# A change to a kernel

A Trainium2 kernel in raw Bass. Each change is traced through the code before it is run; then its result is given, and at the end why.

## The inputs

From the reference program:

~~~python
D_MODEL = 1024
BATCH = 1
SEQ = 256
DEPTH = 1
CHUNK = 64
MIX_WIDTH = D_MODEL
ATT_WIDTH = D_MODEL // 2
HD = 64
N_Q = ATT_WIDTH // HD
N_KV = 2
GROUP = N_Q // N_KV
ML_WIDTH = MIX_WIDTH - ATT_WIDTH
ML_H = 4
ML_D = ML_WIDTH // ML_H
CONV_W = 4
ROPE_THETA = 10000.0
ATT_Q_W = N_Q * HD
ATT_KV_W = N_KV * HD
IN_SIZES = (ATT_Q_W, ATT_KV_W, ATT_KV_W, ML_WIDTH, ML_WIDTH, ML_WIDTH, ML_WIDTH, ML_H, ML_H)
IN_WIDTH = ATT_Q_W + 2 * ATT_KV_W + 4 * ML_WIDTH + 2 * ML_H
N_MEM = 256
MEM_HEADS = 4
MEM_HD = D_MODEL // MEM_HEADS
N_EXPERTS = 32
TOP_K = 4
D_FF = D_MODEL
SWIGLU_LIMIT = 7.0
SWIGLU_ALPHA = 1.702
MOE_BLOCK = 256
DEEPNORM_ALPHA = (2.0 * DEPTH) ** 0.25
DEEPNORM_BETA = (8.0 * DEPTH) ** -0.25
LN_EPS = 1e-5
kernel_name = 'hybrid_swa_mlstm_moe_encoder_layer'
_drawn_inputs = setup_inputs
def setup_inputs(seed: int = 0) -> dict:
    key = jax.random.key(seed)
    ks = iter(jax.random.split(key, 32))
    nrm = lambda shape: jax.random.normal(next(ks), shape, jnp.float32)
    L = DEPTH
    beta = DEEPNORM_BETA
    col_scale = np.concatenate([
        np.ones(ATT_Q_W + ATT_KV_W), np.full(ATT_KV_W, beta),
        np.ones(2 * ML_WIDTH), np.full(ML_WIDTH, beta), np.ones(ML_WIDTH + 2 * ML_H)]).astype(np.float32)
    return {
        'x': nrm((BATCH, SEQ, D_MODEL)),
        'mem': nrm((BATCH, N_MEM, D_MODEL)),
        'w_in': nrm((L, D_MODEL, IN_WIDTH)) * (D_MODEL ** -0.5) * jnp.asarray(col_scale),
        'conv_w': nrm((L, CONV_W, 2 * ML_WIDTH)) * (CONV_W ** -0.5),
        'conv_b': 0.02 * nrm((L, 2 * ML_WIDTH)),
        'attn_sinks': 0.5 * nrm((L, N_Q)),
        'b_igate': 0.1 * nrm((L, ML_H)),
        'b_fgate': jnp.linspace(3.0, 6.0, ML_H)[None, :] + 0.1 * nrm((L, ML_H)),
        'mlstm_norm_w': 1.0 + 0.02 * nrm((L, ML_WIDTH)),
        'w_out': nrm((L, MIX_WIDTH, D_MODEL)) * (MIX_WIDTH ** -0.5) * beta,
        'ln1_g': 1.0 + 0.02 * nrm((L, D_MODEL)),
        'ln1_b': 0.02 * nrm((L, D_MODEL)),
        'w_cq': nrm((L, D_MODEL, D_MODEL)) * (D_MODEL ** -0.5),
        'w_ck': nrm((L, D_MODEL, D_MODEL)) * (D_MODEL ** -0.5),
        'w_cv': nrm((L, D_MODEL, D_MODEL)) * (D_MODEL ** -0.5) * beta,
        'w_co': nrm((L, D_MODEL, D_MODEL)) * (D_MODEL ** -0.5) * beta,
        'ln2_g': 1.0 + 0.02 * nrm((L, D_MODEL)),
        'ln2_b': 0.02 * nrm((L, D_MODEL)),
        'w_router': nrm((L, D_MODEL, N_EXPERTS)) * (D_MODEL ** -0.5),
        'b_router': 0.01 * nrm((L, N_EXPERTS)),
        'w_gu': nrm((L, N_EXPERTS, D_MODEL, 2 * D_FF)) * (D_MODEL ** -0.5) * beta,
        'b_gu': 0.02 * nrm((L, N_EXPERTS, 2 * D_FF)),
        'w_down': nrm((L, N_EXPERTS, D_FF, D_MODEL)) * (D_FF ** -0.5) * beta,
        'b_down': 0.02 * nrm((L, N_EXPERTS, D_MODEL)),
        'ln3_g': 1.0 + 0.02 * nrm((L, D_MODEL)),
        'ln3_b': 0.02 * nrm((L, D_MODEL)),
    }
def setup_inputs(seed=0):
    import zlib
    import numpy as np
    out = dict(_drawn_inputs(seed))
    spreads = {}
    factors = {'conv_b': 8.0,
     'attn_sinks': 56.068,
     'b_igate': 64.0,
     'mlstm_norm_w': 23.522,
     'b_router': 7.414,
     'b_gu': 8.0,
     'b_down': 6.277,
     'ln3_g': 8.03,
     'ln3_b': 7.986}
    for name, (base, spread) in spreads.items():
        noise = np.random.default_rng([zlib.crc32(name.encode()), seed]).standard_normal(out[name].shape)
        drawn = base * np.exp(spread * noise) if base else spread * noise
        out[name] = __import__('jax').numpy.asarray(drawn.astype(out[name].dtype))
    for name, factor in factors.items():
        out[name] = (out[name] * factor).astype(out[name].dtype)
    return out
~~~

## The kernel

This version passes the check below. Parts that the changes do not touch are left out, as marked.

~~~python
from contextlib import ExitStack
import concourse.bass as bass
from concourse import mybir
F32 = mybir.dt.float32
BF16 = mybir.dt.bfloat16
I32 = mybir.dt.int32
U32 = mybir.dt.uint32
ALU = mybir.AluOpType
ACT = mybir.ActivationFunctionType
AX_X = mybir.AxisListType.X
P = 128
D = 1024
SEQ = 256
TT = SEQ // P
KT = D // P
CHUNK = 64
NCHUNK = SEQ // CHUNK
HD = 64
N_Q = 8
N_KV = 2
GROUP = N_Q // N_KV
ML_W = 512
ML_H = 4
CONV_W = 4
N_MEM = 256
MEM_H = 4
MEM_HD = D // MEM_H
N_EXP = 32
TOP_K = 4
D_FF = 1024
LIMIT = 7.0
SWIGLU_ALPHA = 1.702
DEEPNORM_ALPHA = 2.0 ** 0.25
LN_EPS = 1e-5
BIG = 1.0e30
C_AQ, C_AK, C_AV, C_MQ, C_MK, C_MV, C_MO, C_GATE = 0, 512, 640, 768, 1280, 1792, 2304, 2816
SLOTS = 32
GROUPS = P // SLOTS
Q = D // GROUPS
MAX_PASSES = N_EXP + (SEQ * TOP_K) // (SLOTS + 1)
EXP_CHUNKS = 6
UNROLL = 2
LOOPS = N_EXP // UNROLL
SLOT = 4096
RING = 12
FRONT_SLOTS = 6
PIECES = ["mq", "mk", "mo", "mv", "akav", "aq", "ck0", "ck1", "wo0", "wo1", "cv0", "cv1", "cq0", "cq1", "co0", "co1"]
RING_ORDER = [6, 7, 4, 5, 0, 1, 10, 9, 8, 2, 3, 11]
E_TRI, E_ROT, E_COS, E_SIN, E_NEG, E_POS, E_PAR = 0, 128, 256, 512, 768, 896, 1024
E_W = 1024 + 8 + 8 + ML_W
L_ID, L_STRICT, L_IOTA, L_ESTRICT, L_EINCL, L_ROWS, L_W = 0, 128, 256, 320, 352, 384, 640
def front_slot(piece):
    n = PIECES.index(piece)
    return n % FRONT_SLOTS, n // FRONT_SLOTS + 1
def layer_program(nc, x, xT, memT, w_in, conv_p, early, early_par, late, w_out, ln_p, w_cq, w_ck, w_cv, w_co,
                  w_router, b_router, w_gu, b_gu, w_down, b_down, out):
    with ExitStack() as ctx:
        def sb(name, shape, dt=F32):
            return ctx.enter_context(nc.sbuf_tensor(name, shape, dt))
        def sem(name):
            return ctx.enter_context(nc.semaphore(name))
# ... lines 62 to 65 left out
        router_w = sb("router_w", [P, KT, N_EXP])
        brow = sb("brow", [P, N_EXP])
        convp = sb("convp", [P, 8, CONV_W + 1])
        gate_w = sb("gate_w", [P, KT, 8])
        bgu3 = sb("bgu3", [P, 2 * D_FF], BF16)
        sm = sb("sm", [P, 400])
        wk = sb("wk", [P, 3424])
        psum = [ctx.enter_context(nc.psum_tensor(f"bank{i}", [P, 512], F32)) for i in range(8)]
        def slot_words(i):
            return ring[:, i * SLOT:(i + 1) * SLOT]
# ... lines 76 to 83 left out
        xk = S11[:, 0:half].rearrange("p (k t) -> p k t", k=KT)
# ... lines 85 to 92 left out
        av = ebuf[:, 1536:2048].rearrange("p (c d) -> p c d", c=4)
# ... lines 94 to 103 left out
        akT = S7[:, 3080:3080 + CHUNK + SEQ]
# ... lines 105 to 154 left out
        gi = sm[:, 0:16].rearrange("p (t g) -> p t g", t=TT)
        gneg = sm[:, 16:24].rearrange("p (t h) -> p t h", t=TT)
        gln = sm[:, 24:32].rearrange("p (t h) -> p t h", t=TT)
# ... lines 158 to 178 left out
        epsc = sm[:, 298:299]
        slot_landed = [sem(f"slot_landed{i}") for i in range(RING)]
        mixer_done = sem("mixer_done")
        x_landed, xT_landed, memT_landed = sem("x_landed"), sem("xT_landed"), sem("memT_landed")
        early_landed, par_landed, late_landed = sem("early_landed"), sem("par_landed"), sem("late_landed")
        conv_landed, gatew_landed, bgu_landed = sem("conv_landed"), sem("gatew_landed"), sem("bgu_landed")
        router_landed, bdown_landed = sem("router_landed"), sem("bdown_landed")
        ln_landed = [sem(f"ln{i}_landed") for i in range(1, 4)]
        zero_done = sem("zero_done")
        pair_ready = [sem("pair_ready0"), sem("pair_ready1")]
        gates_ready, cum_ready, logf_ready = sem("gates_ready"), sem("cum_ready"), sem("logf_ready")
        exp1, ln1s = sem("exp1"), sem("ln1s")
        diag_ready, crow_ready, mdiag_ready, mrow_ready = sem("diag_ready"), sem("crow_ready"), sem("mdiag_ready"), sem("mrow_ready")
        decay_ready, sraw_ready, wts_ready, num_ready = sem("decay_ready"), sem("sraw_ready"), sem("wts_ready"), sem("num_ready")
# ... lines 193 to 210 left out
        dve_step, act_step, pool_step = sem("dve_step"), sem("act_step"), sem("pool_step")
        stored, final_ready = sem("stored"), sem("final_ready")
        def columns(w, c0, n):
            return w[:, c0:c0 + n].rearrange("(k p) n -> p k n", p=P)
        def slot_view(s, n):
            return slot_words(s)[:, 0:KT * n].rearrange("p (k n) -> p k n", k=KT)
        SOURCE = {"mq": (w_in, C_MQ, 512), "mk": (w_in, C_MK, 512), "mo": (w_in, C_MO, 512), "mv": (w_in, C_MV, 512),
                  "akav": (w_in, C_AK, 256), "aq": (w_in, C_AQ, 512)}
        for nm, w in (("ck", w_ck), ("wo", w_out), ("cv", w_cv), ("cq", w_cq), ("co", w_co)):
            for i in range(2):
                SOURCE[f"{nm}{i}"] = (w, 512 * i, 512)
        gu_rows = w_gu.rearrange("e (c p j) n -> e c p (j n)", p=P, j=2)
        down_rows = w_down.rearrange("e (c g p b) n -> e c p g (b n)", p=P, c=2, b=2)
        front_loads = [len(range(s, len(PIECES), FRONT_SLOTS)) if s < FRONT_SLOTS else 0 for s in range(RING)]
        UNITS = ["mq", "mk", "mo", "mv", "akav", "aq", "rotq", "rotk", "ck0", "ck1", "hmT", "pv", "wo0", "wo1",
                 "cv0", "cv1", "x1T0", "x1T1", "cq0", "cq1", "oT0", "oT1", "co_t0", "co_t1", "x2T0", "x2T1", "logit"]
        PAIR_COUNT = {u: (i % 2, i // 2 + 1) for i, u in enumerate(UNITS)}
        TAKES = {u: {"mq": 4, "mk": 4, "rotk": 1, "logit": 1}.get(u, 2) for u in UNITS}
        taken = {u: sem(f"taken_{u}") for u in UNITS}
        def unit_banks(u):
            p_ = PAIR_COUNT[u][0]
            return psum[2 * p_], psum[2 * p_ + 1]
        def wait_unit(eng, u):
            eng.wait_ge(pair_ready[PAIR_COUNT[u][0]], PAIR_COUNT[u][1])
        def wait_piece_used(eng, piece):
            wait_unit(eng, "co_t1" if piece in ("co0", "co1") else piece)
        def wait_taken(eng, u):
            eng.wait_ge(taken[u], TAKES[u])
        block = ctx.enter_context(nc.Block())
        @block.sync
        def _(sp):
            sp.dma_start(gate_w[:], columns(w_in, C_GATE, 8)).then_inc(gatew_landed, 16)
            sp.dma_start(xk, xT.rearrange("(k p) t -> p k t", p=P)).then_inc(xT_landed, 16)
            for n, piece in enumerate(PIECES):
                if n >= FRONT_SLOTS:
                    wait_piece_used(sp, PIECES[n - FRONT_SLOTS])
                w, c0, width = SOURCE[piece]
                s, _ = front_slot(piece)
                sp.dma_start(slot_view(s, width), columns(w, c0, width)).then_inc(slot_landed[s], 16)
                if n == 3:
                    sp.dma_start(memT_sb, memT.rearrange("(k p) t -> p k t", p=P)).then_inc(memT_landed, 16)
            def load_chunk(e, c, n):
                s = RING_ORDER[n % RING]
                if c < 4:
                    src = gu_rows[e, c] if isinstance(e, int) else gu_rows[bass.ds(e, 1), c].rearrange("o p n -> (o p) n")
                    dst = slot_words(s)
                else:
                    src = down_rows[e, c - 4] if isinstance(e, int) else down_rows[bass.ds(e, 1), c - 4].rearrange("o p g n -> (o p) g n")
                    dst = slot_words(s).rearrange("p (g n) -> p g n", g=2)
                sp.dma_start(dst, src).then_inc(slot_landed[s], 16)
            for n in range(UNROLL * EXP_CHUNKS):
                s = RING_ORDER[n % RING]
                e, c = divmod(n, EXP_CHUNKS)
                if n < RING:
                    if s < FRONT_SLOTS:
                        wait_piece_used(sp, PIECES[max(i for i in range(len(PIECES)) if i % FRONT_SLOTS == s)])
                    elif s < 8:
                        sp.wait_ge(mixer_done, 1)
                    elif s == 8:
                        wait_unit(sp, "oT1")
                    elif s == 9:
                        sp.wait_ge(cpT_ready, MEM_H)
                    elif s == 10:
                        sp.wait_ge(cs_ready, MEM_H)
                    else:
                        wait_unit(sp, "logit")
                load_chunk(e, c, n)
            def load_later(e0, chunks):
                before = [divmod(n + UNROLL * EXP_CHUNKS - RING, EXP_CHUNKS) for n in range(chunks)]
                passes_till = {pu: sp.value_load(cum_i[0:1, bass.ds(e0 + (pu - UNROLL), 1)], min_val=1, max_val=MAX_PASSES)
                               for pu in sorted({pu for pu, _ in before})}
                for n, (pu, pc_) in enumerate(before):
                    sp.wait_ge(chunk_used[pc_], passes_till[pu])
                    sp.nop(nofuse=True)
                    load_chunk(e0 + n // EXP_CHUNKS, n % EXP_CHUNKS, n)
            sp.wait_ge(tables_ready, 1)
            with sp.Fori(1, LOOPS) as it:
                load_later(it * UNROLL, UNROLL * EXP_CHUNKS)
            sp.wait_ge(chunk_used[0], sp.value_load(cum_i[0:1, N_EXP - UNROLL:N_EXP - UNROLL + 1], min_val=1, max_val=MAX_PASSES))
            sp.dma_start(ln3p, ln_p[2:3].to_broadcast([P, 2 * D])).then_inc(ln_landed[2], 16)
            for t in range(TT):
                sp.wait_ge(final_ready, t + 1)
                sp.dma_start(out[t * P:(t + 1) * P, :], res[:, t, :]).then_inc(stored, 16)
            sp.wait_ge(stored, 16 * TT)
        @block.gpsimd
        def _(pool):
            steps_done = [0]
            def link(ins):
                steps_done[0] += 1
                ins.then_inc(pool_step, 1)
                pool.wait_ge(pool_step, steps_done[0])
            nc.gpsimd.memset(av[0:CHUNK, 0, :], 0.0)
            nc.gpsimd.memset(akT[:, 0:CHUNK], 0.0)
            nc.gpsimd.memset(ones[:], 1.0)
            nc.gpsimd.memset(epsc, LN_EPS)
            nc.gpsimd.memset(mv1[:, :, :, P:P + 1], 1.0)
            nc.gpsimd.memset(bgu_raw, 0.0).then_inc(zero_done, 1)
            pool.wait_ge(bgu_landed, 48)
            link(nc.gpsimd.tensor_copy(bgu3[:], bgu_raw))
            link(nc.gpsimd.tensor_tensor(bgu_rest, bgu_raw, bgu3[:], ALU.subtract))
            nc.gpsimd.tensor_copy(bgu3[N_EXP:2 * N_EXP, :], bgu_rest[N_EXP:2 * N_EXP, :])
            low = slice(2 * N_EXP, P)
            link(nc.gpsimd.tensor_copy(bgu3[low, :], bgu_rest[low, :]))
            link(nc.gpsimd.tensor_tensor(bgu_raw[low, :], bgu_rest[low, :], bgu3[low, :], ALU.subtract))
            nc.gpsimd.tensor_copy(bgu3[low, :], bgu_raw[low, :]).then_inc(bgu_split, 1)
        @block.tensor
        def _(pe):
            mm = nc.tensor.matmul
            def open_unit(u):
                i = UNITS.index(u)
                if i > 1:
                    wait_taken(pe, UNITS[i - 2])
                return unit_banks(u)
            def close_unit(u, ins):
                ins.then_inc(pair_ready[PAIR_COUNT[u][0]], 1)
            def landed(piece):
                s, n = front_slot(piece)
                pe.wait_ge(slot_landed[s], 16 * n)
                return slot_view(s, SOURCE[piece][2])
            def project_T(u, rhs):
                banks = open_unit(u)
                w = landed(u)
                for m in range(4):
                    for k in range(KT):
                        ins = mm(banks[m // 2][:, (m % 2) * 256:(m % 2) * 256 + 256], w[:, k, m * P:(m + 1) * P], rhs[:, k, :],
                                 start=k == 0, stop=k == KT - 1)
                    if m == 3:
                        close_unit(u, ins)
                return ins
            def project(u, lhs, order=range(KT), late=None):
                banks = open_unit(u)
                w = landed(u)
                for t in range(TT):
                    for n, k in enumerate(order):
                        if late and t == 0 and n == KT // 2:
                            wait_taken(pe, late)
                        ins = mm(banks[t][:], lhs[:, k, t * P:(t + 1) * P], w[:, k, :], start=n == 0, stop=n == KT - 1)
                close_unit(u, ins)
            pe.wait_ge(xT_landed, 16)
            pe.wait_ge(gatew_landed, 16)
            pe.wait_ge(zero_done, 1)
            for t in range(TT):
                for k in range(KT):
                    ins = mm(psum[4][:, 8 * t:8 * t + 8], xk[:, k, t * P:(t + 1) * P], gate_w[:, k, :], start=k == 0, stop=k == KT - 1)
            ins.then_inc(gates_ready, 1)
            project_T("mq", xk)
            pe.wait_ge(logf_ready, 1)
            pe.wait_ge(early_landed, 16)
            mm(psum[4][:, 16:20], tri, logf[:, 0, :], start=True, stop=True)
            mm(psum[4][:, 20:24], ones[:], logf[:, 0, :], start=True, stop=False)
            mm(psum[4][:, 20:24], tri, logf[:, 1, :], start=False, stop=True).then_inc(cum_ready, 1)
            project_T("mk", xk)
            pe.wait_ge(late_landed, 16)
# ... lines 364 to 366 left out
            def v4(b):
                return psum[b][:].rearrange("p (h s) -> p h s", h=ML_H)
# ... lines 369 to 378 left out
            mm(v4(7), ones[:], diag[:, 1], start=True, stop=False)
            mm(v4(7), ident, pmask4, start=False, stop=True).then_inc(mrow_ready, 1)
            project("mv", xk)
            b0, b1 = open_unit("akav")
            w = landed("akav")
            for k in range(KT):
                mm(b0[:, 0:SEQ], w[:, k, 0:P], xk[:, k, :], start=k == 0, stop=k == KT - 1)
            for t in range(TT):
                for k in range(KT):
                    ins = mm(b1[:, t * P:(t + 1) * P], xk[:, k, t * P:(t + 1) * P], w[:, k, P:2 * P], start=k == 0, stop=k == KT - 1)
            close_unit("akav", ins)
            pe.wait_ge(qk_ready, 2)
            pe.wait_ge(decay_ready, 12)
            for b, (s, t) in enumerate(((0, 0), (0, 1), (1, 1))):
# ... lines 393 to 396 left out
            pe.wait_ge(wts_ready, 3)
            wait_taken(pe, "mv")
            for t in range(TT):
                for h in range(ML_H):
# ... lines 401 to 406 left out
            ins.then_inc(num_ready, 1)
            wait_taken(pe, "aq")
            b = open_unit("rotq")
            for m in range(4):
                ins = mm(b[m // 2][:, (m % 2) * 256:(m % 2) * 256 + 256], rot, aqT[:, m, :], start=True, stop=True)
            close_unit("rotq", ins)
            wait_taken(pe, "akav")
            b = open_unit("rotk")
            close_unit("rotk", mm(b[0][:, 0:SEQ], rot, akT[:, CHUNK:], start=True, stop=True))
            pe.wait_ge(memT_landed, 16)
            project_T("ck0", memT_sb)
            pe.wait_ge(rope_ready, 2)
# ... lines 419 to 455 left out
            def transpose_rows(u, t, done):
                pe.wait_ge(normed, done + t + 1)
                b = open_unit(u)
                for k in range(KT):
                    ins = nc.tensor.transpose(b[k // 4][:, (k % 4) * P:(k % 4) * P + P], res[:, t, k * P:(k + 1) * P], ident)
                close_unit(u, ins)
# ... lines 462 to 503 left out
            def keep_warm(n):
                for _ in range(n):
                    mm(psum[7][:, 0:SEQ], ident, late_c[:, 0:SEQ], start=True, stop=True)
# ... lines 507 to 541 left out
            def strip(bank, g):
                return psum[bank][SLOTS * g:SLOTS * g + SLOTS, :]
            def gather():
                for t in range(TT):
                    for g in range(GROUPS):
                        ins = mm(strip(6, g)[:, 0:Q], hot[:, t, :], res[:, t, Q * g:Q * g + Q],
                                 start=t == 0, stop=t == 1, skip_group_check=True)
                ins.then_inc(gath_done, 1)
            def transpose_gathered():
                for b in range(2):
                    ins = nc.tensor.transpose(psum[5][:, b * P:(b + 1) * P], xrows.rearrange("p (q b) -> p b q", b=2)[:, b, :], ident)
                ins.then_inc(xgT_done, 1)
            def scatter(end=False):
                for t in range(TT):
                    for d in range(2):
                        r = slice(64 * d, 64 * d + 64)
                        ins = mm(psum[2 * t + d][:], scatT[r, t * P:(t + 1) * P], ysb[r, :], start=False, stop=end,
                                 skip_group_check=True)
                        if end:
                            ins.then_inc(scattered, 1)
# ... lines 562 to 572 left out
                def chunk(c):
                    n = u * EXP_CHUNKS + c
                    s = RING_ORDER[n % RING]
                    turn = n // RING + 1
                    pe.wait_ge(slot_landed[s], it * (16 * UNROLL * EXP_CHUNKS // RING) + 16 * (front_loads[s] + turn))
                    return slot_words(s)
# ... lines 579 to 582 left out
                def gate_and_up(cols, g):
                    return cols.rearrange("p (h n) -> p h n", h=2)[:, :, Q * g:Q * g + Q]
                def hidden(g):
                    return strip(4, g).rearrange("p (h n) -> p h n", h=2)
# ... lines 587 to 621 left out
            def all_passes(it, u):
                n_passes = pe.value_load(npass_i[0:1, bass.ds(it * UNROLL + u, 1)], min_val=1, max_val=SEQ // SLOTS)
                with pe.Fori(0, n_passes):
                    expert_pass(it, u)
# ... lines 626 to 635 left out
        def _(act_e):
            steps_done = [0]
            af = nc.scalar.activation
            def link(ins):
                steps_done[0] += 1
                ins.then_inc(act_step, 1)
                act_e.wait_ge(act_step, steps_done[0])
            act_e.dma_start(early_c[:, E_PAR:E_W], early_par.rearrange("(o n) -> o n", o=1).to_broadcast([P, E_W - E_PAR])).then_inc(par_landed, 16)
            act_e.dma_start(early_c[:, 0:E_PAR], early).then_inc(early_landed, 16)
            act_e.dma_start(convp[:], conv_p).then_inc(conv_landed, 16)
            act_e.dma_start(late_c[:], late).then_inc(late_landed, 16)
            act_e.wait_ge(zero_done, 1)
            for i in range(3):
                act_e.dma_start(bgu_raw[N_EXP * i:N_EXP * (i + 1), :], b_gu).then_inc(bgu_landed, 16)
            act_e.dma_start(res[:], x.rearrange("(t p) n -> p t n", p=P)).then_inc(x_landed, 16)
            act_e.dma_start(router_w[:], w_router.rearrange("(k p) n -> p k n", p=P)).then_inc(router_landed, 16)
            act_e.dma_start(brow[:], b_router.rearrange("(o n) -> o n", o=1).to_broadcast([P, N_EXP])).then_inc(router_landed, 16)
            act_e.dma_start(lnp, ln_p[0:1].to_broadcast([P, 2 * D])).then_inc(ln_landed[0], 16)
            act_e.dma_start(bdown, b_down).then_inc(bdown_landed, 16)
            EXP_LN = "natural_log_exp_and_others"
            nc.scalar.preload_act_table_set(EXP_LN)
            act_e.wait_ge(exp1, 1)
            link(af(gneg, gneg, ACT.Exp))
            af(gln, gneg, ACT.Ln, bias=1.0).then_inc(ln1s, 1)
            wait_taken(act_e, "mq")
            af(sigq[:, 0:4], mqT, ACT.Sigmoid).then_inc(sig_ready, 1)
            wait_taken(act_e, "mk")
            af(sigq[:, 4:8], mkT, ACT.Sigmoid).then_inc(sig_ready, 1)
            wait_unit(act_e, "mo")
            for t in range(TT):
                af(sigo[:, t, :], unit_banks("mo")[t][:], ACT.Sigmoid).then_inc(taken["mo"], 1)
            act_e.wait_ge(mrow_ready, 1)
            nc.scalar.preload_act_table_set(EXP_LN)
            for b, s in enumerate((0, 0, 1)):
                for h in range(ML_H):
                    af(decay[:, b, h, :], psum[5 + b][:, h * P:(h + 1) * P], ACT.Exp, bias=csrc[:, s, h:h + 1], scale=-1.0).then_inc(decay_ready, 1)
            act_e.wait_ge(fm_ready, 1)
            af(dmin, fm, ACT.Exp, scale=-1.0).then_inc(dmin_ready, 1)
            wait_unit(act_e, "mv")
            for t in range(TT):
                af(mv1[:, t, :, 0:P], unit_banks("mv")[t][:].rearrange("p (h d) -> p h d", h=ML_H), ACT.Copy).then_inc(taken["mv"], 1)
            wait_unit(act_e, "akav")
            vals = unit_banks("akav")[1][:, 0:2 * P].rearrange("p (t d) -> p t d", t=TT)
            af(av[:, 1, :], vals[:, 0, :], ACT.Copy)
            af(av[:, 3, :], vals[:, 1, :], ACT.Copy)
            af(av[CHUNK:P, 0, :], vals[0:CHUNK, 0, :], ACT.Copy)
            af(av[0:CHUNK, 2, :], vals[CHUNK:P, 0, :], ACT.Copy)
            af(av[CHUNK:P, 2, :], vals[0:CHUNK, 1, :], ACT.Copy).then_inc(taken["akav"], 1)
            def take_T(u, dst, which=(0, 1)):
                wait_unit(act_e, u)
                for i in which:
                    af(dst[:, 2 * i:2 * i + 2, :], unit_banks(u)[i][:].rearrange("p (m t) -> p m t", m=2), ACT.Copy).then_inc(taken[u], 1)
            take_T("aq", aqT)
            act_e.wait_ge(bgu_split, 1)
# ... lines 690 to 696 left out
            link(af(lnt[:, 0:8], hag[:, :, 1], ACT.Ln, bias=epsc))
            af(hrs, lnt[:, 0:8], ACT.Exp, scale=-0.5).then_inc(hln_ready, 1)
            for t in range(TT):
                act_e.wait_ge(pmax_ready, t + 1)
                af(prob[:, t], prob[:, t], ACT.Exp).then_inc(pexp_ready, 1)
                af(asnk[:, t], asnk[:, t], ACT.Exp).then_inc(pexp_ready, 1)
            take_T("ck1", memK[:, 4:8])
            for t in range(TT):
                act_e.wait_ge(pT_ready, t + 1)
                for i in range(2):
                    af(probT[:, t, 4 * i:4 * i + 4, :], psum[4 + 2 * t + i][:].rearrange("p (h q) -> p h q", h=4), ACT.Copy).then_inc(pT_read, 1)
            take_T("pv", tT[:, 0:4])
            def take_rows(u, i):
                wait_unit(act_e, u)
                for t in range(TT):
                    af(memV[:, t, 512 * i:512 * i + 512], unit_banks(u)[t][:], ACT.Copy).then_inc(taken[u], 1)
            def rstd(first, t):
                act_e.wait_ge(var_ready, first + t + 1)
                link(af(lnt[:, 8 + t:9 + t], lag[:, t, 1:2], ACT.Ln, bias=epsc))
                af(lrs[:, t:t + 1], lnt[:, 8 + t:9 + t], ACT.Exp, scale=-0.5).then_inc(lnlog_ready, 1)
            def take_transposed(u, t, halves):
                wait_unit(act_e, u)
                for i in halves:
                    af(tT[:, 4 * i:4 * i + 4, t * P:(t + 1) * P], unit_banks(u)[i][:].rearrange("p (k t) -> p k t", k=4), ACT.Copy).then_inc(taken[u], 1)
# ... lines 721 to 750 left out
            act_e.wait_ge(gath_done, 1)
            af(xrows, psum[6][:, 0:Q], ACT.Copy).then_inc(xrows_ready, 1)
            act_e.wait_ge(xgT_done, 1)
            af(wk[:, 0:2 * P], psum[5][:, 0:2 * P], ACT.Copy).then_inc(xg_ready, 1)
            act_e.wait_ge(tables_ready, 1)
            total = act_e.value_load(cum_i[0:1, N_EXP - 1:N_EXP], min_val=1, max_val=MAX_PASSES)
            nc.scalar.preload_act_table(ACT.Sigmoid)
            with act_e.Fori(0, total) as j:
                act_e.wait_ge(gcl_ready, j + 1)
                af(sgm, gcl, ACT.Sigmoid, scale=SWIGLU_ALPHA).then_inc(sgm_ready, 1)
                act_e.wait_ge(scT_done, j + 1)
                af(scatT, psum[7][:, 0:SEQ], ACT.Copy).then_inc(scT_ready, 1)
                act_e.wait_ge(gath_done, j + 2)
                af(xrows, psum[6][:, 0:Q], ACT.Copy).then_inc(xrows_ready, 1)
                act_e.wait_ge(xgT_done, j + 2)
                af(wk[:, 0:2 * P], psum[5][:, 0:2 * P], ACT.Copy).then_inc(xg_ready, 1)
                act_e.wait_ge(chunk_used[5], j + 1)
                af(ysb, psum[7][:], ACT.Copy).then_inc(y_ready, 1)
            nc.scalar.preload_act_table_set(EXP_LN)
            rstd(2 * TT, 0)
            rstd(2 * TT, 1)
        @block.vector
        def _(dve):
            steps_done = [0]
            v = nc.vector
            def link(ins):
                steps_done[0] += 1
                ins.then_inc(dve_step, 1)
                dve.wait_ge(dve_step, steps_done[0])
            def bc(ap, shape):
                return ap.to_broadcast(shape)
            dve.wait_ge(par_landed, 16)
            dve.wait_ge(gates_ready, 1)
            link(v.tensor_tensor(gi, psum[4][:, 0:16].rearrange("p (t g) -> p t g", t=TT),
                                 bc(bgate.rearrange("p (o g) -> p o g", o=1), [P, TT, 8]), ALU.add))
            link(v.tensor_scalar(gneg, gi[:, :, 4:8], -1.0, None, ALU.mult))
            v.tensor_tensor(gneg, gneg, gi[:, :, 4:8], ALU.min).then_inc(exp1, 1)
            dve.wait_ge(ln1s, 1)
            v.scalar_tensor_tensor(out=logf, in0=gi[:, :, 4:8], scalar=0.0, in1=gln, op0=ALU.min, op1=ALU.subtract).then_inc(logf_ready, 1)
            def conv(u, dst, m0):
                dve.wait_ge(conv_landed, 16)
                wait_unit(dve, u)
                src = [unit_banks(u)[m // 2][:, (m % 2) * 256:(m % 2) * 256 + 256] for m in range(4)]
                base = steps_done[0]
                for back in range(CONV_W):
                    for m in range(4):
                        tap = convp[:, m0 + m, CONV_W - 1 - back:CONV_W - back]
                        if back:
                            dve.wait_ge(dve_step, base + 4 * (back - 1) + m + 1)
                            ins = v.scalar_tensor_tensor(out=dst[:, m, back:], in0=src[m][:, 0:SEQ - back], scalar=tap,
                                                         in1=dst[:, m, back:], op0=ALU.mult, op1=ALU.add)
                        else:
                            ins = v.tensor_scalar(dst[:, m, :], src[m], tap, convp[:, m0 + m, CONV_W:CONV_W + 1], ALU.mult, ALU.add)
                        if back < CONV_W - 1:
                            ins.then_inc(dve_step, 1)
                            steps_done[0] += 1
                        else:
                            ins.then_inc(taken[u], 1)
            conv("mq", mqT, 0)
            dve.wait_ge(late_landed, 16)
            dve.wait_ge(cum_ready, 1)
            link(v.tensor_copy(cumf, psum[4][:, 16:24].rearrange("p (t h) -> p t h", t=TT)))
            link(v.tensor_tensor(csrc, gi[:, :, 0:4], cumf, ALU.subtract))
            idb = bc(ident.rearrange("p (o s) -> p o s", o=1), [P, ML_H, P])
            def diagonals(values, ready):
                for t in range(TT):
                    v.tensor_tensor(diag[:, t], idb, bc(values[:, t].rearrange("p (h o) -> p h o", o=1), [P, ML_H, P]), ALU.mult).then_inc(ready, 1)
# ... lines 818 to 827 left out
            for i, (dst) in enumerate((mqT, mkT)):
                dve.wait_ge(sig_ready, i + 1)
                v.tensor_tensor(dst, dst, sigq[:, 4 * i:4 * i + 4], ALU.mult).then_inc(qk_ready, 1)
            wait_taken(dve, "mo")
            for t in range(TT):
                ins = v.tensor_tensor(sigo[:, t, :], sigo[:, t, :], normw, ALU.mult)
            link(ins)
            wait_unit(dve, "akav")
            v.tensor_copy(akT[:, CHUNK:], unit_banks("akav")[0][:, 0:SEQ]).then_inc(taken["akav"], 1)
            dve.wait_ge(sraw_ready, 1)
            for b in range(3):
                v.scalar_tensor_tensor(out=decay[:, b], in0=psum[5 + b][:].rearrange("p (h t) -> p h t", h=ML_H), scalar=float(P) ** -0.5,
# ... lines 840 to 848 left out
            def scale_numerators(t):
                for h in range(ML_H):
                    v.tensor_scalar(hm[:, t, h, :], psum[4 + 2 * t + h // 2][:, (h % 2) * 129:(h % 2) * 129 + P], den[:, t, h:h + 1], None,
                                    ALU.mult).then_inc(num_read, 1)
            scale_numerators(0)
            cos2 = bc(cosT.rearrange("p (o t) -> p o t", o=1), [P, 2, SEQ])
            sin2 = bc(sinT.rearrange("p (o t) -> p o t", o=1), [P, 2, SEQ])
            wait_unit(dve, "rotq")
            for i in range(2):
                v.tensor_tensor(qrot[:, 2 * i:2 * i + 2], unit_banks("rotq")[i][:].rearrange("p (m t) -> p m t", m=2), sin2, ALU.mult).then_inc(taken["rotq"], 1)
            scale_numerators(1)
            wait_unit(dve, "rotk")
            v.tensor_tensor(akrot, unit_banks("rotk")[0][:, 0:SEQ], sinT, ALU.mult).then_inc(taken["rotk"], 1)
            for i in range(2):
                v.tensor_tensor(aqT[:, 2 * i:2 * i + 2], aqT[:, 2 * i:2 * i + 2], cos2, ALU.mult)
            link(v.tensor_tensor(akT[:, CHUNK:], akT[:, CHUNK:], cosT, ALU.mult))
            wait_taken(dve, "rotq")
            wait_taken(dve, "rotk")
            v.tensor_tensor(aqT, aqT, qrot, ALU.add).then_inc(rope_ready, 1)
            v.tensor_tensor(akT[:, CHUNK:], akT[:, CHUNK:], akrot, ALU.add).then_inc(rope_ready, 1)
# ... lines 869 to 876 left out
            def newton(y, var, n, tmp):
                link(v.tensor_tensor(tmp, y, y, ALU.mult))
                link(v.scalar_tensor_tensor(out=tmp, in0=var, scalar=epsc, in1=tmp, op0=ALU.add, op1=ALU.mult))
                link(v.tensor_scalar(tmp, tmp, -0.5, 1.5, ALU.mult, ALU.add))
                return v.tensor_tensor(y, y, tmp, ALU.mult)
            def window_softmax(t):
                dve.wait_ge(sco_read, 2 * t + 2)
                if t == 0:
                    link(v.memset(prob[0:CHUNK, 0, :, 0:CHUNK], -BIG))
                link(v.reduce_max(amax[:, t], prob[:, t], AX_X))
                link(v.tensor_tensor(amax[:, t], amax[:, t], sinks, ALU.max))
                v.tensor_tensor(asnk[:, t], sinks, amax[:, t], ALU.subtract)
                v.tensor_tensor(prob[:, t], prob[:, t], bc(amax[:, t].rearrange("p (h o) -> p h o", o=1), [P, N_Q, P]), ALU.subtract).then_inc(pmax_ready, 1)
# ... lines 890 to 907 left out
                v.tensor_copy(tT[:, 4 + 2 * i:6 + 2 * i, :], unit_banks("hmT")[i][:].rearrange("p (m t) -> p m t", m=2)).then_inc(taken["hmT"], 1)
            wait_unit(dve, "pv")
            v.memset(nwt[:, 15:16], 0.0).then_inc(mixer_done, 1)
            def statistics(t):
                for i in range(2):
                    ins = v.bn_stats(lst[:, t, i, :], res[:, t, 512 * i:512 * i + 512])
                link(ins)
                v.bn_aggr(lag[:, t, :], lst[:, t].rearrange("p c s -> p (c s)")).then_inc(var_ready, 1)
            def normalise(t, first, ready):
                dve.wait_ge(ln_landed[first // TT], 16)
                par = (lnp, lnp, ln3p)[first // TT]
                dve.wait_ge(var_ready, first + t + 1)
                link(v.scalar_tensor_tensor(out=res[:, t, :], in0=res[:, t, :], scalar=lag[:, t, 0:1], in1=par[:, 0:D], op0=ALU.subtract, op1=ALU.mult))
                dve.wait_ge(lnlog_ready, first + t + 1)
                link(newton(lrs[:, t:t + 1], lag[:, t, 1:2], 1, nwt[:, 8 + t:9 + t]))
                v.scalar_tensor_tensor(out=res[:, t, :], in0=res[:, t, :], scalar=lrs[:, t:t + 1], in1=par[:, D:2 * D], op0=ALU.mult,
                                       op1=ALU.add).then_inc(ready, 1)
            def add_to_residual(t, i, bank):
                c = slice(512 * i, 512 * i + 512)
                return v.scalar_tensor_tensor(out=res[:, t, c], in0=res[:, t, c], scalar=DEEPNORM_ALPHA, in1=bank[:], op0=ALU.mult, op1=ALU.add)
            def take_transposed(u, t):
                wait_unit(dve, u)
                v.tensor_copy(tT[:, 0:4, t * P:(t + 1) * P], unit_banks(u)[0][:].rearrange("p (k t) -> p k t", k=4)).then_inc(taken[u], 1)
# ... lines 931 to 1009 left out
            def mark_tokens(chain):
                chain(v.tensor_tensor(eqf, bc(iota.rearrange("p (o s) -> p o s", o=1), [P, 8, SLOTS]), bc(rel.rearrange("p (j o) -> p j o", o=1), [P, 8, SLOTS]),
                                      ALU.is_equal))
                v.tensor_scalar(rel, rel, -float(SLOTS), None, ALU.add)
                for t in range(TT):
                    ins = v.reduce_sum(hot[:, t, :], eq[:, t].rearrange("p k s -> p s k"), AX_X)
                ins.then_inc(hot_ready, 1)
            def mark_gates(chain, marked):
                dve.wait_ge(hot_ready, marked)
                chain(v.tensor_tensor(eqf, eqf, bc(gate.rearrange("p (j o) -> p j o", o=1), [P, 8, SLOTS]), ALU.mult))
                for t in range(TT):
                    ins = v.reduce_sum(hotg1[:, t, :], eq[:, t].rearrange("p k s -> p s k"), AX_X)
                chain(ins)
                for t in range(TT):
                    v.tensor_copy(hotg[:, t], bc(hotg1[:, t:t + 1, :], [P, GROUPS, SLOTS]))
                chain(v.tensor_scalar(began, first, 0.0, None, ALU.is_le))
                v.scalar_tensor_tensor(out=osel, in0=last, scalar=0.0, in1=began, op0=ALU.is_gt, op1=ALU.mult).then_inc(hotg_ready, 1)
                v.tensor_scalar(first, first, -1.0, None, ALU.add)
                chain(v.tensor_scalar(last, last, -1.0, None, ALU.add))
# ... lines 1029 to 1035 left out
            STEPS = 7
# ... lines 1037 to 1039 left out
                def chain(ins):
                    count[0] += 1
                    ins.then_inc(dve_step, 1)
                    dve.wait_ge(dve_step, j * STEPS + (loop_base + count[0]))
# ... lines 1044 to 1057 left out
            def link(ins):
                tail[0] += 1
                ins.then_inc(tail_step, 1)
                dve.wait_ge(tail_step, tail[0])
# ... lines 1062 to 1069 left out
def tables():
    import numpy as np
    f = np.float32
    inv = (f(1.0) / (f(10000.0) ** (np.arange(0, HD, 2, dtype=f) / f(HD)))).astype(f)
    ang = np.arange(SEQ, dtype=f)[:, None] * inv[None, :]
    ang = np.concatenate([ang, ang], axis=-1).T
    i = np.arange(P)
    early = np.zeros((P, E_PAR), f)
    early[:, E_TRI:E_TRI + P] = i[:, None] <= i[None, :]
    rot = np.zeros((P, P), f)
    for d in range(P):
        if d % HD < HD // 2:
            rot[d + HD // 2, d] = -1.0
        else:
            rot[d - HD // 2, d] = 1.0
    early[:, E_ROT:E_ROT + P] = rot
    early[:, E_COS:E_COS + SEQ] = np.cos(np.concatenate([ang, ang], axis=0))
    early[:, E_SIN:E_SIN + SEQ] = np.sin(np.concatenate([ang, ang], axis=0))
    early[:, E_NEG:E_NEG + P] = np.where(i[None, :] > i[:, None], -BIG, 0.0)
    early[:, E_POS:E_POS + P] = np.where(i[:, None] > i[None, :], BIG, 0.0)
    late = np.zeros((P, L_W), f)
    late[:, L_ID:L_ID + P] = np.eye(P)
    late[:, L_STRICT:L_STRICT + P] = i[:, None] < i[None, :]
    late[:, L_IOTA:L_IOTA + SLOTS] = np.arange(SLOTS)
    e = np.arange(N_EXP)
    late[:N_EXP, L_ESTRICT:L_ESTRICT + N_EXP] = e[:, None] < e[None, :]
    late[:N_EXP, L_EINCL:L_EINCL + N_EXP] = e[:, None] <= e[None, :]
    late[:N_EXP, L_ROWS:L_ROWS + P] = e[:, None] < np.tile(e, 4)[None, :]
    late[:N_EXP, L_ROWS + P:L_ROWS + 2 * P] = e[:, None] <= np.tile(e, 4)[None, :]
    return early, late
def kernel(x, mem, w_in, conv_w, conv_b, attn_sinks, b_igate, b_fgate, mlstm_norm_w, w_out, ln1_g, ln1_b, w_cq, w_ck, w_cv, w_co,
# ... lines 1101 to 1104 left out
    early, late = tables()
    lay = np.ascontiguousarray
    conv = np.concatenate([conv_w[0], conv_b], axis=0)
    aq = w_in[0][:, :C_AK].reshape(D, N_KV, GROUP, HD).transpose(0, 2, 1, 3).reshape(D, C_AK)
    w_in = np.concatenate([aq, w_in[0][:, C_AK:]], axis=1)
    arrays = {
        "x": lay(x[0]), "xT": lay(x[0].T), "memT": lay(mem[0].T), "w_in": lay(w_in),
        "conv_p": lay(conv.reshape(CONV_W + 1, 8, P).transpose(2, 1, 0)),
        "early": early,
        "early_par": np.concatenate([attn_sinks[0], b_igate[0], b_fgate[0], mlstm_norm_w[0]]),
# ... lines 1115 to 1122 left out
    args = [nc.dram_tensor(n, a.shape, mybir.dt.from_np(a.dtype), kind="ExternalInput").ap() for n, a in arrays.items()]
    args.append(nc.dram_tensor("out", (SEQ, D), F32, kind="ExternalOutput").ap())
# ... lines 1125 to 1128 left out
~~~

## The check

Each version is built for the chip and then run in the instruction-level simulator with its race detector on. The run must end, and the outputs must be finite and agree with the reference within bounds. A version can fail by a data race, a semaphore race, a deadlock, NaN or inf, wrong values, a read of memory that it has not written, or a refusal by the build. The simulator fills memory that was never written with NaN and refuses most reads of bytes that still belong to an earlier tile.

## Change 1, to the kernel above

~~~diff
--- before.py
+++ after.py
@@ -33,7 +33,11 @@
 DEEPNORM_ALPHA = 2.0 ** 0.25
 LN_EPS = 1e-5
 BIG = 1.0e30
-C_AQ, C_AK, C_AV, C_MQ, C_MK, C_MV, C_MO, C_GATE = 0, 512, 640, 768, 1280, 1792, 2304, 2816
+C_AQ, C_AK, C_MQ, C_MK, C_MV, C_MO, C_GATE = 0, 512, 768, 1280, 1792, 2304, 2816
+VG = 136
+KV_W = P + VG
+HEAD = 4
+HEAD_K = KT // HEAD
 SLOTS = 32
 GROUPS = P // SLOTS
 Q = D // GROUPS
@@ -44,15 +48,15 @@
 SLOT = 4096
 RING = 12
 FRONT_SLOTS = 6
-PIECES = ["mq", "mk", "mo", "mv", "akav", "aq", "ck0", "ck1", "wo0", "wo1", "cv0", "cv1", "cq0", "cq1", "co0", "co1"]
+PIECES = ["akav", "mq", "mk", "mo", "mv", "aq", "ck0", "ck1", "wo0", "wo1", "cv0", "cv1", "cq0", "cq1", "co0", "co1"]
 RING_ORDER = [6, 7, 4, 5, 0, 1, 10, 9, 8, 2, 3, 11]
 E_TRI, E_ROT, E_COS, E_SIN, E_NEG, E_POS, E_PAR = 0, 128, 256, 512, 768, 896, 1024
 E_W = 1024 + 8 + 8 + ML_W
 L_ID, L_STRICT, L_IOTA, L_ESTRICT, L_EINCL, L_ROWS, L_W = 0, 128, 256, 320, 352, 384, 640
 def front_slot(piece):
     n = PIECES.index(piece)
-    return n % FRONT_SLOTS, n // FRONT_SLOTS + 1
-def layer_program(nc, x, xT, memT, w_in, conv_p, early, early_par, late, w_out, ln_p, w_cq, w_ck, w_cv, w_co,
+    return n % FRONT_SLOTS, n // FRONT_SLOTS + (n % FRONT_SLOTS > 0)
+def layer_program(nc, x, xT, memT, w_kv, w_in, conv_p, early, early_par, late, w_out, ln_p, w_cq, w_ck, w_cv, w_co,
                   w_router, b_router, w_gu, b_gu, w_down, b_down, out):
     with ExitStack() as ctx:
         def sb(name, shape, dt=F32):
@@ -66,7 +70,6 @@
         router_w = sb("router_w", [P, KT, N_EXP])
         brow = sb("brow", [P, N_EXP])
         convp = sb("convp", [P, 8, CONV_W + 1])
-        gate_w = sb("gate_w", [P, KT, 8])
         bgu3 = sb("bgu3", [P, 2 * D_FF], BF16)
         sm = sb("sm", [P, 400])
         wk = sb("wk", [P, 3424])
@@ -179,14 +182,15 @@
         epsc = sm[:, 298:299]
         slot_landed = [sem(f"slot_landed{i}") for i in range(RING)]
         mixer_done = sem("mixer_done")
-        x_landed, xT_landed, memT_landed = sem("x_landed"), sem("xT_landed"), sem("memT_landed")
+        x_landed, memT_landed = sem("x_landed"), sem("memT_landed")
+        head_landed = [sem(f"head_landed{i}") for i in range(HEAD)]
         early_landed, par_landed, late_landed = sem("early_landed"), sem("par_landed"), sem("late_landed")
-        conv_landed, gatew_landed, bgu_landed = sem("conv_landed"), sem("gatew_landed"), sem("bgu_landed")
+        conv_landed, bgu_landed = sem("conv_landed"), sem("bgu_landed")
         router_landed, bdown_landed = sem("router_landed"), sem("bdown_landed")
         ln_landed = [sem(f"ln{i}_landed") for i in range(1, 4)]
         zero_done = sem("zero_done")
         pair_ready = [sem("pair_ready0"), sem("pair_ready1")]
-        gates_ready, cum_ready, logf_ready = sem("gates_ready"), sem("cum_ready"), sem("logf_ready")
+        cum_ready, logf_ready = sem("cum_ready"), sem("logf_ready")
         exp1, ln1s = sem("exp1"), sem("ln1s")
         diag_ready, crow_ready, mdiag_ready, mrow_ready = sem("diag_ready"), sem("crow_ready"), sem("mdiag_ready"), sem("mrow_ready")
         decay_ready, sraw_ready, wts_ready, num_ready = sem("decay_ready"), sem("sraw_ready"), sem("wts_ready"), sem("num_ready")
@@ -215,14 +219,14 @@
         def slot_view(s, n):
             return slot_words(s)[:, 0:KT * n].rearrange("p (k n) -> p k n", k=KT)
         SOURCE = {"mq": (w_in, C_MQ, 512), "mk": (w_in, C_MK, 512), "mo": (w_in, C_MO, 512), "mv": (w_in, C_MV, 512),
-                  "akav": (w_in, C_AK, 256), "aq": (w_in, C_AQ, 512)}
+                  "aq": (w_in, C_AQ, 512)}
         for nm, w in (("ck", w_ck), ("wo", w_out), ("cv", w_cv), ("cq", w_cq), ("co", w_co)):
             for i in range(2):
                 SOURCE[f"{nm}{i}"] = (w, 512 * i, 512)
         gu_rows = w_gu.rearrange("e (c p j) n -> e c p (j n)", p=P, j=2)
         down_rows = w_down.rearrange("e (c g p b) n -> e c p g (b n)", p=P, c=2, b=2)
-        front_loads = [len(range(s, len(PIECES), FRONT_SLOTS)) if s < FRONT_SLOTS else 0 for s in range(RING)]
-        UNITS = ["mq", "mk", "mo", "mv", "akav", "aq", "rotq", "rotk", "ck0", "ck1", "hmT", "pv", "wo0", "wo1",
+        front_loads = [len(range(s, len(PIECES), FRONT_SLOTS)) - (s == 0) if s < FRONT_SLOTS else 0 for s in range(RING)]
+        UNITS = ["akav", "mq", "mk", "mo", "mv", "aq", "rotq", "rotk", "ck0", "ck1", "hmT", "pv", "wo0", "wo1",
                  "cv0", "cv1", "x1T0", "x1T1", "cq0", "cq1", "oT0", "oT1", "co_t0", "co_t1", "x2T0", "x2T1", "logit"]
         PAIR_COUNT = {u: (i % 2, i // 2 + 1) for i, u in enumerate(UNITS)}
         TAKES = {u: {"mq": 4, "mk": 4, "rotk": 1, "logit": 1}.get(u, 2) for u in UNITS}
@@ -239,9 +243,14 @@
         block = ctx.enter_context(nc.Block())
         @block.sync
         def _(sp):
-            sp.dma_start(gate_w[:], columns(w_in, C_GATE, 8)).then_inc(gatew_landed, 16)
-            sp.dma_start(xk, xT.rearrange("(k p) t -> p k t", p=P)).then_inc(xT_landed, 16)
+            kv_w = slot_view(0, KV_W)
+            for i in range(HEAD):
+                kk = slice(HEAD_K * i, HEAD_K * i + HEAD_K)
+                sp.dma_start(xk[:, kk, :], xT[:, kk, :]).then_inc(head_landed[i], 16)
+                sp.dma_start(kv_w[:, kk, :], w_kv[:, kk, :]).then_inc(head_landed[i], 16)
             for n, piece in enumerate(PIECES):
+                if n == 0:
+                    continue
                 if n >= FRONT_SLOTS:
                     wait_piece_used(sp, PIECES[n - FRONT_SLOTS])
                 w, c0, width = SOURCE[piece]
@@ -346,13 +355,17 @@
                             wait_taken(pe, late)
                         ins = mm(banks[t][:], lhs[:, k, t * P:(t + 1) * P], w[:, k, :], start=n == 0, stop=n == KT - 1)
                 close_unit(u, ins)
-            pe.wait_ge(xT_landed, 16)
-            pe.wait_ge(gatew_landed, 16)
+            b0, b1 = open_unit("akav")
+            w = slot_view(0, KV_W)
+            for k in range(KT):
+                if k % HEAD_K == 0:
+                    pe.wait_ge(head_landed[k // HEAD_K], 32)
+                mm(b0[:, 0:SEQ], w[:, k, 0:P], xk[:, k, :], start=k == 0, stop=k == KT - 1)
+                for t in range(TT):
+                    ins = mm(b1[:, VG * t:VG * t + VG], xk[:, k, t * P:(t + 1) * P], w[:, k, P:KV_W], start=k == 0 and t == 0, stop=k == KT - 1,
+                             skip_group_check=True)
+            close_unit("akav", ins)
             pe.wait_ge(zero_done, 1)
-            for t in range(TT):
-                for k in range(KT):
-                    ins = mm(psum[4][:, 8 * t:8 * t + 8], xk[:, k, t * P:(t + 1) * P], gate_w[:, k, :], start=k == 0, stop=k == KT - 1)
-            ins.then_inc(gates_ready, 1)
             project_T("mq", xk)
             pe.wait_ge(logf_ready, 1)
             pe.wait_ge(early_landed, 16)
@@ -379,14 +392,6 @@
             mm(v4(7), ones[:], diag[:, 1], start=True, stop=False)
             mm(v4(7), ident, pmask4, start=False, stop=True).then_inc(mrow_ready, 1)
             project("mv", xk)
-            b0, b1 = open_unit("akav")
-            w = landed("akav")
-            for k in range(KT):
-                mm(b0[:, 0:SEQ], w[:, k, 0:P], xk[:, k, :], start=k == 0, stop=k == KT - 1)
-            for t in range(TT):
-                for k in range(KT):
-                    ins = mm(b1[:, t * P:(t + 1) * P], xk[:, k, t * P:(t + 1) * P], w[:, k, P:2 * P], start=k == 0, stop=k == KT - 1)
-            close_unit("akav", ins)
             pe.wait_ge(qk_ready, 2)
             pe.wait_ge(decay_ready, 12)
             for b, (s, t) in enumerate(((0, 0), (0, 1), (1, 1))):
@@ -640,11 +645,24 @@
                 steps_done[0] += 1
                 ins.then_inc(act_step, 1)
                 act_e.wait_ge(act_step, steps_done[0])
+            act_e.dma_start(convp[:], conv_p).then_inc(conv_landed, 16)
+            act_e.wait_ge(head_landed[HEAD - 1], 32)
             act_e.dma_start(early_c[:, E_PAR:E_W], early_par.rearrange("(o n) -> o n", o=1).to_broadcast([P, E_W - E_PAR])).then_inc(par_landed, 16)
+            act_e.wait_ge(zero_done, 1)
+            EXP_LN = "natural_log_exp_and_others"
+            nc.scalar.preload_act_table_set(EXP_LN)
+            act_e.wait_ge(exp1, 1)
+            link(af(gneg, gneg, ACT.Exp))
+            af(gln, gneg, ACT.Ln, bias=1.0).then_inc(ln1s, 1)
+            vals = unit_banks("akav")[1][:, 0:TT * VG].rearrange("p (t d) -> p t d", t=TT)[:, :, 0:P]
+            af(av[:, 1, :], vals[:, 0, :], ACT.Copy)
+            af(av[:, 3, :], vals[:, 1, :], ACT.Copy)
+            af(av[CHUNK:P, 0, :], vals[0:CHUNK, 0, :], ACT.Copy)
+            af(av[0:CHUNK, 2, :], vals[CHUNK:P, 0, :], ACT.Copy)
+            af(av[CHUNK:P, 2, :], vals[0:CHUNK, 1, :], ACT.Copy).then_inc(taken["akav"], 1)
+            act_e.wait_ge(slot_landed[front_slot("mq")[0]], 16)
             act_e.dma_start(early_c[:, 0:E_PAR], early).then_inc(early_landed, 16)
-            act_e.dma_start(convp[:], conv_p).then_inc(conv_landed, 16)
             act_e.dma_start(late_c[:], late).then_inc(late_landed, 16)
-            act_e.wait_ge(zero_done, 1)
             for i in range(3):
                 act_e.dma_start(bgu_raw[N_EXP * i:N_EXP * (i + 1), :], b_gu).then_inc(bgu_landed, 16)
             act_e.dma_start(res[:], x.rearrange("(t p) n -> p t n", p=P)).then_inc(x_landed, 16)
@@ -652,11 +670,6 @@
             act_e.dma_start(brow[:], b_router.rearrange("(o n) -> o n", o=1).to_broadcast([P, N_EXP])).then_inc(router_landed, 16)
             act_e.dma_start(lnp, ln_p[0:1].to_broadcast([P, 2 * D])).then_inc(ln_landed[0], 16)
             act_e.dma_start(bdown, b_down).then_inc(bdown_landed, 16)
-            EXP_LN = "natural_log_exp_and_others"
-            nc.scalar.preload_act_table_set(EXP_LN)
-            act_e.wait_ge(exp1, 1)
-            link(af(gneg, gneg, ACT.Exp))
-            af(gln, gneg, ACT.Ln, bias=1.0).then_inc(ln1s, 1)
             wait_taken(act_e, "mq")
             af(sigq[:, 0:4], mqT, ACT.Sigmoid).then_inc(sig_ready, 1)
             wait_taken(act_e, "mk")
@@ -674,13 +687,6 @@
             wait_unit(act_e, "mv")
             for t in range(TT):
                 af(mv1[:, t, :, 0:P], unit_banks("mv")[t][:].rearrange("p (h d) -> p h d", h=ML_H), ACT.Copy).then_inc(taken["mv"], 1)
-            wait_unit(act_e, "akav")
-            vals = unit_banks("akav")[1][:, 0:2 * P].rearrange("p (t d) -> p t d", t=TT)
-            af(av[:, 1, :], vals[:, 0, :], ACT.Copy)
-            af(av[:, 3, :], vals[:, 1, :], ACT.Copy)
-            af(av[CHUNK:P, 0, :], vals[0:CHUNK, 0, :], ACT.Copy)
-            af(av[0:CHUNK, 2, :], vals[CHUNK:P, 0, :], ACT.Copy)
-            af(av[CHUNK:P, 2, :], vals[0:CHUNK, 1, :], ACT.Copy).then_inc(taken["akav"], 1)
             def take_T(u, dst, which=(0, 1)):
                 wait_unit(act_e, u)
                 for i in which:
@@ -780,11 +786,13 @@
             def bc(ap, shape):
                 return ap.to_broadcast(shape)
             dve.wait_ge(par_landed, 16)
-            dve.wait_ge(gates_ready, 1)
-            link(v.tensor_tensor(gi, psum[4][:, 0:16].rearrange("p (t g) -> p t g", t=TT),
+            wait_unit(dve, "akav")
+            link(v.tensor_tensor(gi, unit_banks("akav")[1][:, 0:TT * VG].rearrange("p (t g) -> p t g", t=TT)[:, :, P:VG],
                                  bc(bgate.rearrange("p (o g) -> p o g", o=1), [P, TT, 8]), ALU.add))
             link(v.tensor_scalar(gneg, gi[:, :, 4:8], -1.0, None, ALU.mult))
             v.tensor_tensor(gneg, gneg, gi[:, :, 4:8], ALU.min).then_inc(exp1, 1)
+            dve.wait_ge(zero_done, 1)
+            v.tensor_copy(akT[:, CHUNK:], unit_banks("akav")[0][:, 0:SEQ]).then_inc(taken["akav"], 1)
             dve.wait_ge(ln1s, 1)
             v.scalar_tensor_tensor(out=logf, in0=gi[:, :, 4:8], scalar=0.0, in1=gln, op0=ALU.min, op1=ALU.subtract).then_inc(logf_ready, 1)
             def conv(u, dst, m0):
@@ -832,8 +840,6 @@
             for t in range(TT):
                 ins = v.tensor_tensor(sigo[:, t, :], sigo[:, t, :], normw, ALU.mult)
             link(ins)
-            wait_unit(dve, "akav")
-            v.tensor_copy(akT[:, CHUNK:], unit_banks("akav")[0][:, 0:SEQ]).then_inc(taken["akav"], 1)
             dve.wait_ge(sraw_ready, 1)
             for b in range(3):
                 v.scalar_tensor_tensor(out=decay[:, b], in0=psum[5 + b][:].rearrange("p (h t) -> p h t", h=ML_H), scalar=float(P) ** -0.5,
@@ -1105,10 +1111,13 @@
     early, late = tables()
     lay = np.ascontiguousarray
     conv = np.concatenate([conv_w[0], conv_b], axis=0)
+    def rows_by_partition(a):
+        return lay(a.reshape(KT, P, a.shape[1]).transpose(1, 0, 2))
+    w_kv = rows_by_partition(np.concatenate([w_in[0][:, C_AK:C_MQ], w_in[0][:, C_GATE:]], axis=1))
     aq = w_in[0][:, :C_AK].reshape(D, N_KV, GROUP, HD).transpose(0, 2, 1, 3).reshape(D, C_AK)
     w_in = np.concatenate([aq, w_in[0][:, C_AK:]], axis=1)
     arrays = {
-        "x": lay(x[0]), "xT": lay(x[0].T), "memT": lay(mem[0].T), "w_in": lay(w_in),
+        "x": lay(x[0]), "xT": rows_by_partition(x[0].T), "memT": lay(mem[0].T), "w_kv": w_kv, "w_in": lay(w_in),
         "conv_p": lay(conv.reshape(CONV_W + 1, 8, P).transpose(2, 1, 0)),
         "early": early,
         "early_par": np.concatenate([attn_sinks[0], b_igate[0], b_fgate[0], mlstm_norm_w[0]]),
~~~

### Trace

1. Hunks in order.
- Constants: `C_AV` goes; `VG = 136`, `KV_W = 264`, `HEAD = 4`, `HEAD_K = 2` arrive.
- `PIECES` puts "akav" first, so slots of "mq", "mk", "mo", "mv" become 1 to 4. `front_slot` count drops by one for slot 0. The signature gains `w_kv`.
- `gate_w` goes. Semaphores `xT_landed`, `gatew_landed`, `gates_ready` go; four `head_landed` arrive.
- `SOURCE` loses "akav"; `front_loads[0]` drops by one; `UNITS` starts with "akav".
- SP: eight head DMAs into `xk` and slot 0; n=0 is skipped.
- PE: akav moves to the front, with gates in bank 1; the gate matmuls to bank 4 and the old akav block go.
- ACT: DMA order, the exp/ln pair and the `av` copies move up; new waits on `head_landed[3]` and `slot_landed[1]`.
- DVE: `gi` read from bank 1; the `akT` copy moves up behind `zero_done`.
- Host: `w_kv` and `xT` are laid out by partition.

2. Host data. `rows_by_partition(x[0].T)` turns [1024, 256] into (8,128,256) and then [128,8,256]; element [p,k,t] is row k*128+p, the same mapping as the old `"(k p) t -> p k t"`. `w_kv` takes columns 512:768 and 2816:2824 of the unpermuted `w_in[0]`, before `w_in` is rebound: 256 + 8 = 264 = `KV_W`. The query permutation touches only columns below 512. The array order x, xT, memT, w_kv, w_in agrees with the signature; the call itself is left out.

3. Head loads. `slot_view(0, 264)` is 2112 words of 4096. For i=0, `kk` is 0:2; for i=3, 6:8. Each `head_landed[i]` gets two increments of 16, and both waiters ask for 32. Two DMAs share the semaphore, and the Trainium skill's page on DMA warns that partial counts say nothing; 32 is the full total, so both have landed.

4. Slot counts. Does slot 0's count still fit? Loads counted there are n=6 (ck0) and n=12 (cq0): `front_slot` gives 6//6 + 0 = 1 and 12//6 + 0 = 2, so waits of 16 and 32. For slot 1, mq gives 0+1 = 1 and ck1 gives 2. `front_loads` becomes 2,3,3,3,2,2, then zeros. The first expert wait on slot 0 is 16*(2+1) = 48, which is the third counted load. Each trip adds 16*12//12 = 16. All agree.

5. Slot reuse. ck0 enters slot 0 after `wait_piece_used(sp, "akav")`, meaning `pair_ready[0] >= 1`. `close_unit("akav", ins)` sits on the last matmul, and matmuls complete in program order, so all reads of `kv_w` are over. The n=7 load into slot 1 waits for mq likewise: pair 1, count 1. `memT` is still issued at n == 3.

6. PSUM accumulation in bank 1. The two token groups are interleaved: does one wipe the other? At k=0, t=0 has start=True and clears the bits of the whole bank on all four quadrants. At k=0, t=1 has start=False onto columns 136:272, whose bits are clear, so it overwrites. For k=1 to 7 both add. This is the first idiom of the Trainium skill's PSUM page, with disjoint columns. 272 columns fit in 512. Bank 0 has its own group, started once at k=0.

7. Operands. The stationary `xk[:, k, t*P:...]` is 128x128, and the moving `w[:, k, 128:264]` is 136 wide. The output holds av in 0:128 and gates in 128:136 per t. DVE reads `[:, :, P:VG]`, shape [P,2,8], as `gi` expects. Only one tensor input is in PSUM. ACT reads `[:, :, 0:P]`; the five copies keep their former partition moves.

8. Does ACT read bank 1 with no `wait_unit`? It waits `exp1 >= 1`. DVE signals `exp1` on the third of its ops, after `wait_unit(dve, "akav")` and after linked completion of the `gi` read. So PE's writes and DVE's bank 1 read are both before ACT's reads. DVE then reads bank 0 for `akT` while ACT reads bank 1: different banks, no collision. PE meanwhile writes banks 2 and 3 for mq.

9. Unit pairs after the shift: akav pair 0 count 1, mq pair 1 count 1, mk pair 0 count 2, mo pair 1 count 2, mv pair 0 count 3, aq pair 1 count 3; rotq onwards unchanged. Printed PE calls run akav, mq, mk, mv in this order; mo and aq lie among lines left out, so their exact places are not shown. `open_unit("mk")` waits `taken["akav"] >= 2`: one from ACT's last copy, one from DVE's `akT` copy. No other pair user writes before those.

10. Could the new order deadlock? ACT issues convp, waits for the heads (SP needs nothing), issues `early_par`, waits `zero_done` (Pool needs nothing), then `exp1`. DVE needs `par_landed` and akav, both available, gives `exp1`, copies `akT`, then waits `ln1s`, which ACT gives next. ACT then waits `slot_landed[1] >= 16`, which SP's n=1 load meets without a wait, and issues `early` and `late`. PE waits for `logf_ready` and `early_landed` only after mq; both arrive. mk then finds akav taken. mo waits for mq's four, which `conv` supplies from `convp`; aq waits for mo's two, which ACT's sigmoid supplies before its `mrow_ready` wait. No cycle closes in printed lines.

11. Moved writes. `av[CHUNK:P, 0, :]` and the rest are written after ACT's `zero_done` wait; Pool's memset of `av[0:CHUNK, 0, :]` is disjoint and earlier anyway. `akT[:, CHUNK:]` is disjoint from `akT[:, 0:CHUNK]` and follows `zero_done`. Does anything use those bytes in the meantime? `av` is `ebuf` 1536:2048 and `akT` is `S7` 3080:3400. Neighbouring views are left out. Sizes suggest the space beneath is exactly filled: `decay` is 3*4*128 = 1536 words and `mv1` is 2*4*129 = 1032, with 2048 + 1032 = 3080. That is consistent with private regions, though not proof.

12. Pool's `bgu` chain against the earlier `av` writes: formerly these writes also came before ACT's `bgu_split` wait, with no order against Pool; the new order puts them before the bgu DMAs in ACT's program, still with no order against Pool.

13. Removed waits. `zero_done` on PE now follows akav, which reads only `xk` and slot 0, neither memset by Pool in any printed line. `ones[:]` is first read after that wait. `xT_landed` and `gatew_landed` are replaced by PE having passed all four head waits before `project_T("mq", xk)`. Bank 4 columns 16:24 open with their own start=True, needing nothing from the vanished gate matmuls.

14. Later readers of `akT`: rotk's matmul waits for `taken["akav"]`, already 2, and DVE's in-place cos multiply follows `wait_unit(dve, "rotk")`, which depends on it. Activation tables: `EXP_LN` is loaded before Exp and Ln, with Copy in every set; the Sigmoid after it follows the same order as before.

15. Stale names: `C_AV`, `gate_w`, `xT_landed` and `gates_ready` occur in no printed line after the edit. Semaphores grow by one net; SBUF shrinks by 64 words per partition.

16. Weighing: no fault follows from the printed lines. The riskiest new access is the interleaved accumulation in bank 1, closed by `start=k == 0 and t == 0`; next is ACT's read without its own unit wait, closed by `exp1` behind `wait_unit(dve, "akav")`. What remains is the unseen aliases of `ebuf` and `S7`. The forecast is a pass.

Verdict before the run: it passes the check (chance of passing: 87 in 100).

### Result

The version passed the check. It also gave the right result on a Trainium2 chip.

## Why change 1 passed

A near version failed with a data race:

~~~text
PsumBankConflict: PSUM bank conflict (core 0): DVE READ(bank1) and the earlier Activation READ(bank1) both use PSUM bank 1, partitions 0-31, and nothing orders them: the earlier instruction is Activation instruction #7 and engine DVE is only synchronized with Activation instructions through #0.
Prior Instruction I-1291 : ACT Activation out=[dt.float32@ring_set+3182336:[[49152, 64], [1, 128]]] in=[dt.float32@bank1_set+136:[[512, 64], [1, 128]], 0, 1, 0] func=ActivationFunctionType.Copy  update:S[taken_akav]++1
[cut]
~~~

From that version to this one:

~~~diff
--- before.py
+++ after.py
@@ -650,5 +650,9 @@
             act_e.dma_start(early_c[:, E_PAR:E_W], early_par.rearrange("(o n) -> o n", o=1).to_broadcast([P, E_W - E_PAR])).then_inc(par_landed, 16)
             act_e.wait_ge(zero_done, 1)
-            wait_unit(act_e, "akav")
+            EXP_LN = "natural_log_exp_and_others"
+            nc.scalar.preload_act_table_set(EXP_LN)
+            act_e.wait_ge(exp1, 1)
+            link(af(gneg, gneg, ACT.Exp))
+            af(gln, gneg, ACT.Ln, bias=1.0).then_inc(ln1s, 1)
             vals = unit_banks("akav")[1][:, 0:TT * VG].rearrange("p (t d) -> p t d", t=TT)[:, :, 0:P]
             af(av[:, 1, :], vals[:, 0, :], ACT.Copy)
@@ -667,9 +671,4 @@
             act_e.dma_start(lnp, ln_p[0:1].to_broadcast([P, 2 * D])).then_inc(ln_landed[0], 16)
             act_e.dma_start(bdown, b_down).then_inc(bdown_landed, 16)
-            EXP_LN = "natural_log_exp_and_others"
-            nc.scalar.preload_act_table_set(EXP_LN)
-            act_e.wait_ge(exp1, 1)
-            link(af(gneg, gneg, ACT.Exp))
-            af(gln, gneg, ACT.Ln, bias=1.0).then_inc(ln1s, 1)
             wait_taken(act_e, "mq")
             af(sigq[:, 0:4], mqT, ACT.Sigmoid).then_inc(sig_ready, 1)
~~~

The fragile place is bank 1 of unit "akav". The change puts the gates beside the values there, so DVE reads it for `gi` and ACT reads it for the five `av` copies. Both follow PE's `close_unit("akav", ins)`, but that signal does not order the two readers. The Trainium skill's PSUM page counts a ScalarE read against a VectorE read of one bank and quadrant as a collision, even at disjoint columns.

The line that keeps it right is `act_e.wait_ge(exp1, 1)` above the copies. DVE raises `exp1` on its third op, after `link` has waited for the `gi` read. Of unit "akav" DVE then reads only bank 0, for `akT`.

The near version had `wait_unit(act_e, "akav")` there and waited for `exp1` later. Its message names an ACT Copy at `bank1_set+136` that updates `taken_akav`, which is the fifth copy, against a DVE read of bank 1. The DVE operand is cut, but the `gi` read is the only DVE read of bank 1 before `dve.wait_ge(ln1s, 1)`, and in the near version a read after that wait would have been ordered behind the copies. In the old kernel the gates lay in `psum[4]`, so bank 1 of that unit had ACT alone as reader.

The rule is in the skill page and the message alike. The near version on a chip: not run.

The trace in hindsight. Step 8 decided it: ACT's copies have no unit wait of their own, and `exp1` behind the linked `gi` read orders both engines on bank 1. Step 6 closed the other risk, the interleaved groups, by `start=k == 0 and t == 0`. Step 11 rested on left-out views and a guess from sizes (1536, 1032, 3080), and step 9 left the places of mo and aq open; the result shows that neither failed in this run. Step 16 ranked the accumulation above ACT's read of bank 1, while the near version broke at that read.

To carry over. When a change packs two results into one PSUM bank that different engines read, check that one reader waits for the other's completion, not only for the matmul that filled the bank.
